# A change to a kernel

A Trainium2 kernel in Tile. Each change is traced through the code before it is run; then its result is given, and at the end why.

## The inputs

From the reference program:

~~~python
D_MODEL = 1024
BATCH = 1
SEQ = 2048
DEPTH = 1
DEC_BATCH = 8
DEC_SEQ = 16
PAST_LEN = 2048
CHUNK = 64
RET_HEADS = 4
RET_DK = 128
RET_DV = 128
RET_THETA = 10000.0
RET_W = RET_HEADS * RET_DV
SWA_HEADS = 8
SWA_KV_HEADS = 2
SWA_HD = 64
SWA_REP = SWA_HEADS // SWA_KV_HEADS
SWA_WINDOW = 128
SWA_NB = SWA_WINDOW // CHUNK
SWA_ROT_DIM = SWA_HD // 4
SWA_THETA = 500000.0
SWA_W = SWA_HEADS * SWA_HD
MIX_W = RET_W + SWA_W
D_FF = 4 * D_MODEL
PROJ_SPLITS = (RET_HEADS * RET_DK, RET_HEADS * RET_DK, RET_W, RET_W, SWA_W, SWA_KV_HEADS * SWA_HD, SWA_KV_HEADS * SWA_HD)
PROJ_OFFSETS = tuple(int(o) for o in np.cumsum(PROJ_SPLITS)[:-1])
PROJ_W = int(sum(PROJ_SPLITS))
ALPHA = (2.0 * DEPTH) ** 0.25
BETA = (8.0 * DEPTH) ** -0.25
LN_EPS = 1e-5
GN_EPS = 1e-5
NEG_INF = -1e30
kernel_name = "hybrid_retention_swa_streaming_step"
_drawn_inputs = setup_inputs
def setup_inputs(seed: int = 0) -> dict:
    key = jax.random.key(seed)
    ks = jax.random.split(key, 16)
    win = min(SWA_WINDOW, PAST_LEN)
    f32 = jnp.float32
    return {
        "x_prompt": jax.random.normal(ks[0], (BATCH, SEQ, D_MODEL), f32),
        "x_sample": jax.random.normal(ks[1], (DEC_BATCH, DEC_SEQ, D_MODEL), f32),
        "cache_swa_k": jax.random.normal(ks[2], (DEPTH, DEC_BATCH, win, SWA_KV_HEADS, SWA_HD), f32),
        "cache_swa_v": jax.random.normal(ks[3], (DEPTH, DEC_BATCH, win, SWA_KV_HEADS, SWA_HD), f32),
        "state_ret": 0.5 * jax.random.normal(ks[4], (DEPTH, DEC_BATCH, RET_HEADS, RET_DK, RET_DV), f32),
        "w_in": jax.random.normal(ks[5], (DEPTH, D_MODEL, PROJ_W), f32) * D_MODEL ** -0.5,
        "ret_gn_w": 1.0 + 0.02 * jax.random.normal(ks[6], (DEPTH, RET_W), f32),
        "swa_sinks": 0.5 * jax.random.normal(ks[7], (DEPTH, SWA_HEADS), f32),
        "w_out": jax.random.normal(ks[8], (DEPTH, MIX_W, D_MODEL), f32) * (MIX_W ** -0.5) * BETA,
        "ln1_w": 1.0 + 0.02 * jax.random.normal(ks[9], (DEPTH, D_MODEL), f32),
        "ln1_b": 0.02 * jax.random.normal(ks[10], (DEPTH, D_MODEL), f32),
        "w_up": jax.random.normal(ks[11], (DEPTH, D_MODEL, D_FF), f32) * D_MODEL ** -0.5,
        "w_down": jax.random.normal(ks[12], (DEPTH, D_FF, D_MODEL), f32) * (D_FF ** -0.5) * BETA,
        "ln2_w": 1.0 + 0.02 * jax.random.normal(ks[13], (DEPTH, D_MODEL), f32),
        "ln2_b": 0.02 * jax.random.normal(ks[14], (DEPTH, D_MODEL), f32),
    }
def setup_inputs(seed=0):
    import zlib
    import numpy as np
    out = dict(_drawn_inputs(seed))
    spreads = {}
    factors = {'ret_gn_w': 23.077,
     'swa_sinks': 64.0,
     'ln1_w': 2.733,
     'ln1_b': 2.766,
     'ln2_w': 7.536,
     'ln2_b': 7.888,
     'cache_swa_k': 2.799}
    for name, (base, spread) in spreads.items():
        noise = np.random.default_rng([zlib.crc32(name.encode()), seed]).standard_normal(out[name].shape)
        drawn = base * np.exp(spread * noise) if base else spread * noise
        out[name] = __import__('jax').numpy.asarray(drawn.astype(out[name].dtype))
    for name, factor in factors.items():
        out[name] = (out[name] * factor).astype(out[name].dtype)
    return out
~~~

## The kernel

This version passes the check below. Parts that the changes do not touch are left out, as marked.

~~~python
import math
from contextlib import ExitStack
import concourse.bass as bass
import concourse.tile as tile
from concourse import mybir
from concourse._compat import with_exitstack
F32 = mybir.dt.float32
F32R = mybir.dt.float32r
AF = mybir.ActivationFunctionType
ALU = mybir.AluOpType
AX = mybir.AxisListType
P = 128
DM = 1024
KT = 8
NT = 17
SAMPLE = 16
RH = 4
DK = 128
FB = 32
FG = 2
ALPHA = 2.0 ** 0.25
# ... lines 22 to 28 stand in the diff
C_SM = 24
C_TRI = 32
C_BTRI = C_TRI + P
# ... lines 32 to 35 left out
    return math.exp(math.log1p(-(2.0 ** (-5.0 - h))) * e)
MARGIN = 0.3
WARM = 3
# ... lines 39 to 44 stand in the diff
        self.free = {"PE": 0.0, "ACT": 0.0, "DVE": 0.0, "POOL": 0.0, "SP": 0.0, "DMA": 0.0}
        self.wr, self.rd, self.fence = {}, {}, {}
        self.tasks, self.seq, self.clock, self.inside = [], 0, 0.0, False
# ... lines 48 to 51 left out
    def region(ap):
# ... lines 53 to 56 left out
        st = max(1, dims[0][0])
# ... lines 58 to 73 left out
    def ready(self, *aps, eng="PE"):
        out = 0.0
        for ap in aps:
            name, reg = self.region(ap)
            if name:
                out = max(out, self.latest(self.wr, name, reg, eng), self.fence.get(name, 0.0))
        return out
    def soon(self, *aps):
        return self.ready(*aps) + MARGIN
# ... lines 83 to 107 left out
    def last(self, name):
        return max([t for tab in (self.wr, self.rd) for t, _ in tab.get(name, {}).values()] + [0.0])
    def add(self, gen):
        self.seq += 1
        t = [self.now, self.seq, gen, False]
        self.tasks.append(t)
        self.step(t)
        return t
# ... lines 116 to 129 left out
    def until(self, cond):
        n = 0
        while not cond():
# ... lines 133 to 136 left out
            assert n < 20000, "the tasks wait for each other"
@with_exitstack
def tile_layer(ctx: ExitStack, tc: tile.TileContext, A: dict, O: dict):
    nc = tc.nc
    cpool = ctx.enter_context(tc.tile_pool(name="cpool", bufs=1))
    sb = ctx.enter_context(tc.tile_pool(name="sb", bufs=1))
    dpool = ctx.enter_context(tc.tile_pool(name="dpool", bufs=1, space=bass.MemoryType.DRAM))
    psp = ctx.enter_context(tc.tile_pool(name="psp", bufs=1, space=bass.MemoryType.PSUM))
    ctx.enter_context(tc.manual_schedule())
    S = Sched()
# ... lines 147 to 153 left out
    def room(tag, n=1):
        return live[tag] + n <= CAP[tag]
    def take(tag, shape, dt=F32):
        if not room(tag):
            assert not S.inside, f"no room in {tag}"
            S.until(lambda: room(tag))
        live[tag] += 1
        cnt[0] += 1
        t = (psp if tag in PS else sb).tile(shape, dt, tag=tag, bufs=CAP[tag], name=f"{tag}_{ph[0]}_{cnt[0]}")
        name = t.tensor.name if hasattr(t, "tensor") else t.name
        tag_of[name] = tag
        S.fence[name] = min(freed[tag])
        freed[tag].remove(S.fence[name])
        return t
    lent, spare_blocks = [], []
# ... lines 169 to 178 left out
    def drop(*tiles):
        for t in tiles:
            name = t.tensor.name if hasattr(t, "tensor") else t.name
            mine = [u for u in lent if u.tensor.name == name]
            if mine:
                i = (t.offset % DM) // 512
                spare_blocks.append(mine[0][:, 512 * i:512 * i + 512])
                continue
            tag = tag_of.pop(name)
            live[tag] -= 1
            freed[tag].append(S.last(name) + S.ALIEN)
            for tab in (S.wr, S.rd):
                tab.pop(name, None)
    def wait_room(tag, n=1):
        while not room(tag, n):
            yield S.now + 0.3
    def tiny(n, tag="tiny"):
        cnt[0] += 1
        return sb.tile([P, n], F32, tag=tag, bufs=36 if tag == "tiny" else 6, name=f"{tag}_{ph[0]}_{cnt[0]}")
# ... lines 198 to 204 left out
    def matmul(out, lhsT, rhs, start, stop, again=False):
        n = size(rhs)
        cost = max(0.110, n * 0.4167e-3 + 0.0135) if rhs.dtype == F32R else max(0.12, n * 1.67e-3)
        if lhsT.shape[0] == 64 or out.shape[0] == 64:
            cost *= 0.55
        S.run("PE", lambda: nc.tensor.matmul(out, lhsT, rhs, start=start, stop=stop, skip_group_check=again),
              [out], [lhsT, rhs], cost)
    def transpose(out, in_):
        S.run("PE", lambda: nc.tensor.transpose(out, in_, ident), [out], [in_], 0.110)
    def act(out, in_, func, scale=1.0, bias=None, accum=None):
        kw = {"scale": scale}
        if bias is not None:
            kw["bias"] = bias
        if accum is not None:
            kw["accum_out"] = accum
        n = len(aps(scale, bias, accum))
        S.run("ACT", lambda: nc.scalar.activation(out, in_, func, **kw), aps(out, accum), aps(in_, scale, bias),
              0.06 + 0.83e-3 * size(out) + 0.09 * n)
# ... lines 223 to 228 left out
    def copy(out, in_):
        n = size(out)
        ta = S.start_of("ACT", [out], [in_]) + 0.06 + 0.83e-3 * n
        tv = S.start_of("DVE", [out], [in_]) + dcost(out) + 0.3
        (acopy if ta <= tv else vcopy)(out, in_)
# ... lines 234 to 243 left out
    def affine(out, in_, w, b):
        n = size(out)
        ta = S.start_of("ACT", [out], [in_]) + 0.24 + 0.83e-3 * n
        tv = S.start_of("DVE", [out], [in_]) + dcost(out) + 0.3
        if ta <= tv:
            act(out, in_, AF.Identity, scale=w, bias=b)
        else:
            vts(out, in_, w, b, ALU.mult, ALU.add)
# ... lines 252 to 280 left out
    lnT = cpool.tile([P, 16], F32, name="lnT")
# ... lines 282 to 286 left out
    at = [0] * RH
# ... lines 288 to 295 left out
    NF = FB // FG
    LEFT = ("11", "S3", "S2", "S1", "12", "S4", "22")
    kept = [[dpool.tile([P, DM], F32, name=f"kept_{j}_{i}") for i in range(7)] for j in range(NF)]
    kept_d = [[dpool.tile([P, DM], F32, name=f"keptd_{j}_{i}") for i in range(7)] for j in range(max(STR))]
    DOWN = ("11", "S3", "S2", "S1", "22", "12", "S4")
    UP = ("11", "12", "S3", "S2", "S1", "S4", "22")
    LEFT_LOOP = ("11", "S3", "S2", "S1", "12", "S4", "22")
    SIDE = ((0, "11"), (0, "12"), (0, "S2"), (0, "S3"), (0, "S1"), (1, "11"), (0, "S4"), (0, "22"), (1, "12"),
            (1, "S2"), (1, "S3"), (1, "S1"), (1, "S4"), (1, "22"))
    ENDING = ((0, "S1"), (1, "11"), (0, "S4"), (1, "12"), (1, "S2"), (0, "22"), (1, "S1"), (1, "S3"), (1, "S4"),
              (1, "22"))
    def plan(gi):
        out = [("U", 0, "11"), ("U", 0, "12"), ("U", 1, "11"), ("U", 1, "12"), ("U", 2, "11"), ("U", 2, "12"),
               ("U", 0, "S3"), ("U", 0, "S2"),
# ... lines 310 to 319 stand in the diff
        return out
    def left_order(j, made):
        if j == 0:
# ... lines 323 to 325 left out
    wseq = []
    for gi in range(len(GROUPS)):
        wseq += [("raw", (gi, "kv", p), A["wskv"][p]) for p in range(2)]
        wseq += [("raw", (gi, "sq", p), A["wsq"][p]) for p in range(4)]
        wseq += [("raw", (gi, "ret", h, p), A["wret"][h, p]) for h in range(RH) for p in range(4)]
        wseq += [("raw", (gi, "out", nh, p), A["wout"][nh, p]) for nh in range(2) for p in range(4)]
        if gi:
# ... lines 333 to 340 stand in the diff
            made = gi == 0 and j > 0
            up_[j] = [("up", (gi, "up", f), A["wup"][f]) for f in range(2 * j, 2 * j + 2)] if made else []
            up_[j] += [("op", (gi, "op") + jo, None) for jo in left_order(j, made)]
        dn_ = [[("raw", (gi, "dn", f), A["wdn"][f]) for f in range(fg * FG, fg * FG + FG)] for fg in range(NF)]
        wseq += up_[0]
        for j in range(2, NF):
            wseq += dn_[j - 2] + up_[j]
        wseq += dn_[NF - 2] + dn_[NF - 1]
    raws, pieces = {}, {}
    halves = {key[1:]: dpool.tile([2, P, DM], F32, name="halves_" + "_".join(map(str, key[1:])))
              for kind, key, src in wseq
              if kind == "raw" and key[0] == 0 and (key[1] != "dn" or key[2] >= 2 * min(STR[1:]))}
    def weight_loader():
        for kind, key, src in wseq:
# ... lines 355 to 371 left out
    def weight_splitter():
        temps = {}
        for kind, key, src in wseq:
# ... lines 375 to 402 left out
            for i in range(n):
                sl = slice(i * DM // n, (i + 1) * DM // n)
# ... lines 405 to 415 left out
    def first_operands():
        for j in range(2):
# ... lines 418 to 423 left out
            todo = [("11", a11, None), ("12", a12, None), ("S3", None, (a11, a21, ALU.subtract)), ("22", a22, None),
# ... lines 425 to 448 left out
    def right_operands():
# ... lines 450 to 464 left out
        def save(j, o, w):
            yield S.ready(w, eng="SP") - 0.3
            dma(kept_d[j][DOWN.index(o)], w.bitcast(F32))
# ... lines 468 to 473 left out
        for j in range(max(STR)):
            while ph[0] == "0mlp":
                yield S.now + 1.0
            if tag == "raw" and (j == EARLY or late[0]):
# ... lines 478 to 484 stand in the diff
            held[0] -= 2 * (tag == "w")
            for i, t in enumerate(src):
                dma(t, A["wdn"][2 * j + i])
# ... lines 488 to 507 left out
        yield S.ready(h, l, eng="SP") - 0.3
# ... lines 509 to 511 left out
        gi, what, j, o = key
# ... lines 513 to 526 left out
        yield S.ready(r0, r1, eng="DVE")
# ... lines 528 to 543 left out
        yield S.ready(src, eng="ACT")
# ... lines 545 to 551 left out
        yield S.ready(w, eng="SP") - 0.3
# ... lines 553 to 555 left out
    def idle(eng="DVE", slack=SLACK):
# ... lines 557 to 568 left out
        if key in stores:
            finish(stores.pop(key))
        if key in owner:
# ... lines 572 to 574 left out
    xraws, xblocks, xcount, xissued = {}, {}, {}, set()
    xlist = [(gi, b) for gi, tiles in enumerate(GROUPS) for b in range((len(tiles) + 2) // 3)]
    def x_part(gi, b, p):
        w = P * len(GROUPS[gi][3 * b:3 * b + 3])
        off = (sum(len(g) for g in GROUPS[:gi]) + 3 * b) * P * DM
# ... lines 580 to 587 stand in the diff
        xraws[gi, b, p] = r
        xissued.add((gi, b, p))
    def x_first():
# ... lines 591 to 595 left out
    def x_loader():
        for gi, b in xlist[1:]:
            while open_x[0] < gi:
# ... lines 599 to 603 left out
        for gi, b in xlist:
# ... lines 605 to 621 left out
        for kk in range(2):
            drop(*xblocks.pop((gi, b, kk)))
    open_x = [0]
    def mm3(ps, lh, ll, rh, rl, first, last, again=False):
# ... lines 626 to 635 left out
        yield S.ready(t, eng="POOL")
        gtt(r, t, mhalf, ALU.pow)
        yield S.ready(r, eng="DVE") - 0.3
# ... lines 639 to 641 left out
        yield S.ready(sums, eng="DVE")
# ... lines 643 to 650 left out
        yield S.ready(v, eng="DVE")
# ... lines 652 to 672 left out
    def load_last_ln():
        wb = [[take("y", [P, 512]) for _ in range(2)] for _ in range(2)]
        for i in range(2):
            for nh in range(2):
                dma(wb[i][nh], A["ln"][2 + i][512 * nh:512 * nh + 512].partition_broadcast(P))
        return wb
# ... lines 679 to 688 left out
    def kv_task(t, si, ps, kTall, vall):
# ... lines 690 to 696 left out
        yield S.ready(krf, eng="DVE")
        rope_small(kr, 2, t, kb[:, P:2 * P])
        if t >= NT - 2:
            nm = "p" if t == NT - 2 else "s"
# ... lines 701 to 704 left out
        yield from wait_room("rt")
        tp = take("rt", [P, P])
# ... lines 707 to 710 left out
    def sq_task(t, ps, qT):
        yield from wait_room("u3")
        qs = take("u3", [P, 8, 64])
        qf = qs.rearrange("p h d -> p (h d)")
        act(qf, ps, AF.Copy, scale=0.125)
        drop(ps)
        yield S.ready(qf, eng="DVE")
        yield from wait_room("xT")
        qb = take("xT", [P, 256])
        rope_small(qs, 8, t, qb)
        drop(qb)
        yield S.soon(qf)
        yield from wait_room("rt")
        tp = take("rt", [P, 4, P])
        for j in range(4):
            transpose(tp[:, j, :], qf[:, P * j:P * j + P])
        drop(qs)
        nb = 8 if t == SAMPLE else 2
        copy(qT.rearrange("p (c j t) -> p c j t", c=nb, j=4), tp.rearrange("p j (c t) -> p c j t", c=nb))
# ... lines 730 to 772 stand in the diff
                vtt(den[:, cs], den[:, cs], es[:, cs], ALU.add)
                vrecip(rec[:, cs], den[:, cs])
                for g in range(2):
                    r = rec[:, 4 * c + 2 * g:4 * c + 2 * g + 2].unsqueeze(2).broadcast_to([P, 2, hi - lo])
                    vtt(pb[g][:, :, sl], pb[g][:, :, sl], r, ALU.mult)
            yield S.soon(*pb)
            while not (room("sw", 2) and room("u3", 2)):
                yield S.now + 0.3
            ph_, pts = take("sw", [P, 2, 2 * P]), [take("u3", [P, 3, 2 * P]) for g in range(2)]
            hq = P if t > 0 else 64
            for hp in range(2):
                for g in range(2):
                    transpose(ph_[0:hq, g, P * hp:P * hp + P], pb[g][:, hp, P:P + hq])
            for g in range(2):
                while not room("sw"):
                    yield S.now + 0.3
                pt = take("sw", [P, 2, 2 * P])
                for c in range(2):
                    for hp in range(2):
                        if whole[c] is not None:
                            transpose(pt[:, c, P * hp:P * hp + P], pb[g][:, hp, 256 * c:256 * c + P])
                drop(pb[g])
                c0 = 0 if t > 0 else 1
                copy(pts[g][:, c0:2, :], pt[:, c0:2, :])
                copy(pts[g][0:hq, 2, :], ph_[0:hq, g, :])
# ... lines 798 to 806 stand in the diff
                        matmul(pv[c][gs, :], vall[:, slot[t] - 1 + c, gs], pts[g][:, c, :], True, not half[c])
            for c in range(2):
                for g, gs in enumerate(gsl):
# ... lines 810 to 815 stand in the diff
            drop(*pv)
    def swa_sample_task(ti, si, sq_tasks, qTs, kTall, vall, mix):
        while not sq_tasks[ti] or not sq_tasks[ti][3]:
            yield S.now + 0.5
        qT = qTs[ti]
        for hb in range(2):
            yield from wait_room("u3", 5)
            kt, cv, vn = take("u3", [P, 4, 144]), take("u3", [P, 4, P]), take("u3", [32, 4, P])
            dma(kt[:, :, 0:128], A["ck"][4 * hb:4 * hb + 4].rearrange("b p k -> p b k"))
            dma(cv, A["cv"][4 * hb:4 * hb + 4].rearrange("b k f -> k b f"))
            ks = si * P + 64 * hb
            vcopy(kt[:, :, 128:144], kTall[:, ks:ks + 64].rearrange("p (b t) -> p b t", b=4))
            gzero(vn)
            yield S.ready(vn, eng="SP")
            for i in range(4):
                b = 4 * hb + i
                dma(vn[0:16, i, :], vall[16 * b:16 * b + 16, si, :])
            yield S.soon(kt, cv, vn, qT)
            for pr in range(2):
# ... lines 835 to 838 left out
                for i in range(2):
                    b = 4 * hb + 2 * pr + i
                    for g in range(2):
                        gs = slice(64 * g, 64 * g + 64)
                        matmul(ps[gs, i, :], qT[gs, 64 * b:64 * b + 64], kt[gs, 2 * pr + i, :], True, True)
                mx, nm, den, es, rec = tiny(2), tiny(2), tiny(2), tiny(2), tiny(2)
# ... lines 845 to 866 left out
                pts = take("u3", [P, 4, P])
# ... lines 868 to 871 left out
                yield from wait_room("sw")
# ... lines 873 to 880 left out
                for g in range(2):
                    gs = slice(64 * g, 64 * g + 64)
# ... lines 883 to 888 left out
    def ret_task(t, h, ps, rope_t, mix):
# ... lines 890 to 905 left out
        k = r[:, 1].rearrange("p u f -> p (u f)")
        act(vd, v, AF.Copy, scale=cst[:, C_VS + col:C_VS + col + 1])
# ... lines 908 to 913 stand in the diff
        copy(qk, bk[:, 0:2, :])
        yield S.soon(qk)
        sp, op, kv = bk[:, 2, :], bk[:, 3, :], bk[:, 0, :]
        matmul(sp, qk[:, 1, :], qk[:, 0, :], True, True)
        vstt(sm, sp, cst[:, C_KS + col:C_KS + col + 1], btri if smp else tri, ALU.mult, ALU.mult)
        yield S.soon(sm)
        s = state[h]
        alone = t == 0
        if smp:
            matmul(op, sm, v, True, False)
            yield from wait_room("u3", 4)
            hs = [slice(64 * hb, 64 * hb + 64) for hb in range(2)]
# ... lines 926 to 937 left out
            kvs = [take("sw", [P, 512]) for hb in range(2)]
# ... lines 939 to 941 left out
            for hb in range(2):
                matmul(kvs[hb], k[hs[hb], :], vm[hs[hb]].rearrange("p b e -> p (b e)"), True, True)
            drop(qp, vm)
            for hb in range(2):
                so = sold[hb].rearrange("p b e -> p (b e)")
                vstt(so, so, gamma_pow(h, 16), kvs[hb], ALU.mult, ALU.add)
            drop(*kvs)
            yield S.ready(*sold, eng="SP")
            for hb in range(2):
                dma(O["ret_s"][h][:, 4 * hb:4 * hb + 4, :], sold[hb])
            drop(*sold)
# ... lines 953 to 958 stand in the diff
            matmul(kv, k, vd, True, True)
            at[h] = t + 1
        bs, mv = tiny(12, "tiny12"), tiny(2)
        bn_stats(bs[:, 0:6], op)
        bn_aggr(mv, bs[:, 0:6])
        if not smp:
            if alone:
# ... lines 966 to 973 left out
        yield S.soon(sm)
        transpose(bk[:, 1, :], sm)
        drop(bundle)
        act(mix[:, h, :], bk[:, 1, :], AF.Copy, scale=gnh[:, h:h + 1])
        drop(bk)
    def ln1_task(ti, n, z, wt, bt, st, R, made, part):
        mv = tiny(2)
        bn_aggr(mv, st.rearrange("p (c x) -> p c x", c=2))
        r = yield from rstd_task(mv[:, 1:2], LN_EPS)
        nb = tiny(1)
        vstt(nb, mv[:, 0:1], -1.0, r, ALU.mult, ALU.mult)
# ... lines 985 to 991 stand in the diff
        key = ti // 2
        def put(name, src):
            h, l = (x[:, :, o:o + w] for x in R[name])
            yield S.ready(src, eng="ACT")
# ... lines 996 to 1017 stand in the diff
                    part[key, 3 + kk] = S.add(put("11" if kk == 0 else "21", t))
                    made.add((key, 0, kk))
                elif kk == 0:
                    while (key, 0, 0) not in made or not part[key, 3][3]:
                        yield S.now + 0.3
                    t1 = part[key, 0]
                    vtt(t1, t, t1, ALU.subtract)
                    puts.append(S.add(put("T1", t1)))
                    part[key, 2] = t
                else:
                    puts.append(S.add(put("22", t)))
                    t1, t4, t3 = part[key, 0], part[key, 1], part[key, 2]
                    vtt(t3, t, t3, ALU.subtract)
                    puts.append(S.add(put("T3", t3)))
                    while (key, 0, 1) not in made or not (puts[0][3] and part[key, 4][3]):
                        yield S.now + 0.3
                    yield S.ready(t3, eng="DVE")
                    vtt(t1, t, t1, ALU.subtract)
                    puts.append(S.add(put("T2", t1)))
                    yield S.ready(t1, eng="DVE")
                    vtt(t4, t4, t1, ALU.subtract)
# ... lines 1039 to 1048 stand in the diff
            yield from idle()
            vtt(z[i], z[i], wt[:, 512 * i:512 * i + 512], ALU.mult)
    def alpha_task(*ts):
# ... lines 1052 to 1057 left out
    def shift_task(z, bt, scaled, base):
        while not all(t[3] for t in scaled):
            yield S.now + 0.3
        for i in range(2):
            yield from idle("DVE", 0.3)
            if i and base is not None:
                vtt(z[i], z[i], base, ALU.subtract)
            else:
                vtt(z[i], z[i], bt[:, 512 * i:512 * i + 512], ALU.add)
    def sum_task(y, out):
        yield S.ready(y, eng="ACT")
        act(y, y, AF.Copy, accum=out)
    def ln2_task(t, z, wt, bt, st, ends, sums):
        while not all(t[3] for t in sums):
            yield S.now + 0.2
        yield from norm_task(z, wt, bt, st, 9.0 if ends else 0.4, not ends)
        for nh in (1, 0):
# ... lines 1075 to 1086 stand in the diff
    def relu2(c, clipped):
        ta = S.start_of("ACT", [c], [c]) + (2 - clipped) * (0.06 + 0.83e-3 * size(c))
        if ta < S.start_of("DVE", [c], [c]) + dcost(c) + 0.2:
# ... lines 1090 to 1094 left out
    def split_task(c, f, v, W, n, hT):
        while f not in hT and not room("u3", 2):
# ... lines 1097 to 1101 left out
        parts = [(slice(a, b), hh[:, o:o + b - a], hl[:, o:o + b - a]) for a, b, o in cuts]
        yield S.ready(c, eng="ACT")
        for sl, h, l in parts:
            acopy(h, c[:, sl])
        yield S.ready(hh, eng="DVE")
        for sl, h, l in parts:
# ... lines 1108 to 1110 left out
        yield S.ready(ps, eng="ACT")
# ... lines 1112 to 1117 left out
        yield S.ready(ps, eng="DVE")
# ... lines 1119 to 1129 left out
        yield S.ready(ps, eng="ACT")
# ... lines 1131 to 1163 left out
        yield S.ready(a21, eng="DVE")
# ... lines 1165 to 1168 left out
        yield S.ready(a21, eng="DVE")
# ... lines 1170 to 1190 left out
        while not all(t[3] for t in tasks):
# ... lines 1192 to 1194 left out
    def norm_end(tasks, ts):
        while not all(t[3] for t in tasks):
            yield S.now + 0.3
        drop(*ts)
    def finish(*tasks):
        S.until(lambda: all(t[3] for t in tasks))
    E, turn, taken, at_pair, late = None, [0], [], [0], [False]
# ... lines 1202 to 1206 left out
    ps = take("mm", [P, 512])
# ... lines 1208 to 1214 left out
    for gi, tiles in enumerate(GROUPS):
# ... lines 1216 to 1218 left out
        slot = {t: i + 1 for i, t in enumerate(sorted(tiles))}
        def proj(ti, keys, width, last_w, last_x):
            return proj_side([ti], keys, width, last_w, last_x)[0]
        def proj_side(tis, keys, width, last_w, last_x):
            per = DM // width
            pss = [take("mm" if not i or not room("sw") else "sw", [P, width]) for i in range(len(tis))]
            b = tis[0] // 3
            for k in range(0, KT, per):
                for ti, ps in zip(tis, pss):
                    o = (ti % 3) * P
                    for kt in range(k, k + per):
                        hw, lw = weight(keys[k // per])
# ... lines 1231 to 1240 left out
        pss = [take("sw", [P, 256]) for _ in range(3)]
        kv_tasks = []
        for p in range(4):
            for ti in range(3):
# ... lines 1245 to 1249 left out
                if p == 3 and ti == 0:
                    kTall, vall = take("kvln", [P, 7 * P]), take("kvln", [P, 7, P])
# ... lines 1252 to 1256 left out
        for ti in range(3, n):
            kv_tasks.append(S.add(kv_task(tiles[ti], slot[tiles[ti]], proj(ti, keys, 256, ti == n - 1, False), kTall, vall)))
        ph[0] = f"{gi}sq"
        mixr = [None] * n
        mixs, qTs, sq_tasks = [None] * n, [None] * n, [None] * n
        keys = [(gi, "sq", p) for p in range(4)]
        swa = []
        for ti, t in enumerate(tiles):
            ps = proj(ti, keys, 512, ti == n - 1, False)
            if ti == 0:
                finish(*kv_tasks)
                if gi < len(GROUPS) - 1:
                    i = slot[max(t for t in tiles if t != SAMPLE)]
                    dma(carry[gi][:, 0, :], kTall[:, i * P:i * P + P])
                    dma(carry[gi][:, 1, :], vall[:, i, :])
            qTs[ti] = take("y", [P, 512])
            mixs[ti] = take("y", [P, 4, P])
            sq_tasks[ti] = S.add(sq_task(t, ps, qTs[ti]))
            if ti == 0:
                swa = [S.add(swa_task(tiles, slot, sq_tasks, qTs, kTall, vall, mixs))]
        ph[0] = f"{gi}ret"
        rope = take("xT", [P, 6, P])
# ... lines 1279 to 1290 stand in the diff
            keys = [(gi, "ret", h, p) for p in range(4)]
            if h == 2 and SAMPLE in tiles:
                finish(*swa)
                ti = tiles.index(SAMPLE)
                swa.append(S.add(swa_sample_task(ti, slot[SAMPLE], sq_tasks, qTs, kTall, vall, mixs[ti])))
            for tis in [[ti] for ti in range(n - 2)] + ([[n - 2, n - 1]] if gi == 1 else [[n - 2], [n - 1]]):
# ... lines 1297 to 1300 left out
                pss = proj_side(tis, keys, 512, tis[-1] == n - 1, h == RH - 1 and (ti % 3 == 2 or tis[-1] == n - 1))
                for ti, ps in zip(tis, pss):
# ... lines 1303 to 1311 left out
        lw, lb = load_ln()
        R, made, part = {}, set(), {}
# ... lines 1314 to 1316 left out
        for ui, u in enumerate(units):
            nh, ti = u
            t = tiles[ti]
            if ui + 1 < len(units):
                stage_mix(units[ui + 1])
            finish(mts[u])
            ps = take("mm", [P, 512])
            for kt in range(KT):
                key = (gi, "out", nh, kt // 2)
                hw, lw_ = weight(key)
                mh, ml = boxes[u][kt // 4]
                o = (kt % 2) * 512
# ... lines 1329 to 1335 stand in the diff
            drop(ps)
            if not nh:
                stats[ti] = cpool.tile([P, 12], F32, tag=f"st{ti}", bufs=1, name=f"st_{gi}_{ti}")
            bn_stats(stats[ti][:, 6 * nh:6 * nh + 6], z[ti][nh])
            if ui == n // 2 and gi:
                late[0] = True
            if nh:
# ... lines 1343 to 1346 left out
                ln_tasks[ti] = S.add(ln1_task(ti, n, z[ti], lw, lb, stats[ti], R, made, part))
        ph[0] = f"{gi}mlp"
        W = P * n // 2
        hT, up_tasks, ln2_tasks = {}, {}, []
# ... lines 1351 to 1361 left out
        def bank(wide=False):
# ... lines 1363 to 1367 left out
        def up_unit(j, order):
            tasks = up_tasks[j] = []
            banks, s1, s2, s4, t4 = {}, [], [], [], None
            whole = j < STR[gi]
# ... lines 1372 to 1374 left out
            def add(gen):
                tasks.append(S.add(gen))
                return tasks[-1]
            def sink(u, v):
                def keep(c):
# ... lines 1380 to 1382 left out
            def ready(o):
                if o in ("11", "12"):
                    return all((c, 3 + (o == "12")) in part and part[c, 3 + (o == "12")][3] for c in pairs)
                return all((c, 1) in made for c in pairs)
# ... lines 1387 to 1396 left out
            for o in order:
                if o == "11":
                    t1 = add(keep_task(go(o, "a", True), W, s1))
# ... lines 1400 to 1405 left out
                elif o == "S2":
                    finish(t1)
                    t2 = add(keep_task(go(o, "a", False), W, s2))
                elif o == "S1":
                    finish(t2)
                    t4 = add(keep_task(go(o, "a", False), W, s4))
                    if "d" in banks:
                        add(add_task(s4, banks["d"][:, 0:W], False, sink(1, 1), now))
                elif o == "S4":
                    finish(t4)
                    add(direct_task(go(o, "a", False), W, sink(0, 1)))
                else:
                    S.until(lambda: len(s4) > 1)
# ... lines 1419 to 1425 stand in the diff
            for c in pairs:
                ps = bank()
                sl = slice(P * c, P * c + P)
                for i, (t, (wh, wl)) in enumerate(zip(ts, ws)):
                    mm3(ps, t[:, 0, sl], t[:, 1, sl], wh, wl, i == 0, i == 1)
                if o in E:
                    if p == 0:
                        acopy(E[o][c], ps)
                    else:
                        vtt(E[o][c], E[o][c], ps, ALU.add)
                else:
                    v, nh = {"12": (0, 0), "S4": (0, 1), "22": (1, 0), "S1": (1, 1)}[o]
# ... lines 1438 to 1448 left out
        def downs(fs, last):
# ... lines 1450 to 1453 left out
            banks, sts, sums = {}, {}, {}
# ... lines 1455 to 1469 left out
            for k, (ti, nh) in enumerate(items):
# ... lines 1471 to 1475 left out
                if gi:
                    finish(combines[ti // 2])
                vtt(y, y, ps, ALU.add)
                drop(ps)
                if last:
                    if not nh:
                        sts[ti] = tiny(12, "tiny12") if ends else tiny(2)
                    if ends:
                        bn_stats(sts[ti][:, 6 * nh:6 * nh + 6], y)
                    else:
                        sums.setdefault(ti, []).append(S.add(sum_task(y, sts[ti][:, nh:nh + 1])))
# ... lines 1487 to 1492 stand in the diff
                    pass
        def shift():
            return [S.add(shift_task(z[ti], lb, ln_tasks, z[ti + 1][1] if gi and ti % 2 == 0 else None))
                    for ti in range(n)]
        if not gi:
# ... lines 1498 to 1503 left out
            for j in range(2, NF):
# ... lines 1505 to 1507 left out
                dn = downs((2 * j - 4, 2 * j - 3), False)
# ... lines 1509 to 1516 left out
                drain(dn, u)
            open_x[0] = gi + 1
            lw, lb = load_last_ln()
            drain(downs(range(2 * NF - 4, 2 * NF), True))
            S.add(norm_end(ln2_tasks, lw + lb))
            continue
        S.until(lambda: not live["raw"])
        e = [take("raw", [P, 2, 512]) for _ in range(4)] + [take("st", [P, 512])]
        acc = [t[:, i, :] for t in e[:4] for i in range(2)] + [e[4]]
        E = {o: acc[3 * i:3 * i + 3] for i, o in enumerate(("11", "S2", "S3"))}
        us, shifts = {}, []
# ... lines 1528 to 1533 stand in the diff
                us[j] = up_unit(j, [o_ for i_, o_ in SIDE if not i_] if j == STR[gi] else
                                [o_ for w_, j_, o_ in plan(gi) if (w_, j_) == ("U", j)])
            if not shifts and (w, j, o) == ("U", 0, "S3"):
                shifts = shift()
# ... lines 1538 to 1543 stand in the diff
        drain(*last)
        S.until(lambda: lent and all_back())
        kvs, lent[:], spare_blocks[:] = list(lent), [], []
        drop(*kvs)
        lw, lb = load_last_ln()
        dn = downs(range(FB - 4, FB), True)
        finish(*combines)
        drop(*e)
        E = None
        open_x[0] = gi + 1
        drain(dn)
        ends = S.add(norm_end(ln2_tasks, lw + lb))
# ... lines 1556 to 1584 left out
def kernel(**inputs):
# ... lines 1586 to 1590 left out
    I = {k: np.asarray(v) for k, v in inputs.items()}
    x = np.concatenate([I["x_prompt"].reshape(2048, DM), I["x_sample"].reshape(P, DM)], 0)
    xt = []
    for tiles in GROUPS:
# ... lines 1595 to 1625 left out
    feeds, A, O = {}, {}, {}
    for k, a in arrays.items():
        a = np.ascontiguousarray(a)
        feeds[f"in_{k}_dram"] = a
        A[k] = nc.dram_tensor(f"in_{k}_dram", a.shape, _mybir.dt.from_np(a.dtype), kind="ExternalInput").ap()
    for k, s in outs.items():
        O[k] = nc.dram_tensor(f"out_{k}_dram", s, _mybir.dt.float32, kind="ExternalOutput").ap()
# ... lines 1633 to 1635 left out
    R = {k: res[f"out_{k}_dram"] for k in outs}
# ... lines 1637 to 1641 left out
~~~

## The check

Each version is built for the chip and then run in the instruction-level simulator with its race detector on. The run must end, and the outputs must be finite and agree with the reference within bounds. A version can fail by a data race, a semaphore race, a deadlock, NaN or inf, wrong values, a read of memory that it has not written, or a refusal by the build. The simulator fills memory that was never written with NaN and refuses most reads of bytes that still belong to an earlier tile. Tile gives a tile its slot at its first write; tiles of one tag take their slots in the order in which the code first writes them, while other ready work may be reordered; a deadlock over slots is found when the kernel is built.

## Change 1, to the kernel above

~~~diff
--- before.py
+++ after.py
@@ -22,7 +22,7 @@
 LN_EPS = 1e-5
 GN_EPS = 1e-5
 GROUPS = [[0, 1, 2, 3, 4], [5, 6, 7, 8, 9, 10], [16, 11, 12, 13, 14, 15]]
-STR = [0, 14, 14]
+STR = [0, 16, 14]
 EARLY = 8
 AHEAD = 5
 C_KS, C_VS, C_E2 = 0, 8, 16
@@ -39,6 +39,7 @@
 QUIET = 1.0
 XSLACK = 2.5
 SLACK = 1.0
+JOIN = 4.0
 class Sched:
     ALIEN, OWN = 0.2, 0.07
     def __init__(self):
@@ -310,10 +311,10 @@
                ("U", 1, "S3"), ("U", 0, "S1"), ("U", 1, "S2"), ("U", 0, "S4"), ("U", 0, "22"), ("U", 1, "S1"),
                ("U", 1, "S4"), ("U", 1, "22")]
         for p in range(STR[gi] // 2):
-            us = [("U", 2 * p + 2 + i, o) for i, o in SIDE]
+            us = [("U", 2 * p + 2 + i, o) for i, o in SIDE if 2 * p + 2 + i < NF]
             if not p:
                 us = us[2:]
-            if 2 * p + 2 == STR[gi]:
+            if 2 * p + 2 == STR[gi] < NF:
                 us = [u for u in us if u[1] == STR[gi]][:4]
             for i, o in enumerate(DOWN):
                 out += us[len(us) * i // 7:len(us) * (i + 1) // 7] + [("D", p, o)]
@@ -333,8 +334,9 @@
             for w, j, o in plan(gi):
                 wseq += [("op", (gi, "op", j, o), None)] if w == "U" else \
                         [("op", (gi, "dop", 2 * j + i, o), None) for i in range(2)]
-            wseq += [("op", (gi, "op", NF - 2 + i, o), None) for i, o in ENDING]
-            wseq += [("raw", (gi, "dn", f), A["wdn"][f]) for f in range(FB - 4, FB)]
+            if STR[gi] < NF:
+                wseq += [("op", (gi, "op", NF - 2 + i, o), None) for i, o in ENDING]
+                wseq += [("raw", (gi, "dn", f), A["wdn"][f]) for f in range(FB - 4, FB)]
             continue
         up_ = {}
         for j in [0] + list(range(2, NF)):
@@ -478,7 +480,7 @@
                 while ph[0] != "1mlp" or E is None:
                     yield S.now + 1.0
                 tag, held[0] = "w", 4
-            while j > EARLY and at_pair[0] < j - EARLY:
+            while j > EARLY and at_pair[0] < 0.85 * (j - EARLY):
                 yield S.now + 1.0
             yield from space(2)
             src = [take(tag, [P, DM]) for _ in range(2)]
@@ -580,8 +582,9 @@
         if p % 2 == 0:
             yield from wait_room("xT", 2)
             xblocks[gi, b, p // 2] = (take("xT", [P, 4, 384], F32R), take("xT", [P, 4, 384], F32R))
-        tag = "raw" if gi else "u3"
-        yield from wait_room(tag)
+        tag = "u3" if not gi else "w" if STR[gi - 1] == NF else "raw"
+        while not room(tag) or (tag == "w" and len(xraws) > 1):
+            yield S.now + 0.3
         r = take(tag, [P, 2, w])
         src = A["xt"][off + 2 * P * w * p:off + 2 * P * w * (p + 1)]
         dma(r, src.rearrange("(p k t) -> p k t", p=P, k=2))
@@ -730,43 +733,54 @@
         drop(tp)
     def swa_task(tiles, slot, sq_tasks, qTs, kTall, vall, mixs):
         gsl = [slice(0, 64), slice(64, 128)]
-        for ti, t in enumerate(tiles):
-            if t == SAMPLE:
-                continue
-            while not sq_tasks[ti] or not sq_tasks[ti][3]:
-                yield S.now + 0.5
-            qT = qTs[ti]
+        todo = [(ti, t) for ti, t in enumerate(tiles) if t != SAMPLE]
+        def spans(t):
+            return [(0, 192, 0), (64, 256, 192)] if t > 0 else [(128, 192, 128), (128, 256, 256)]
+        def have(ti):
+            return bool(sq_tasks[ti]) and sq_tasks[ti][3]
+        def keys_of(t):
             k0 = (slot[t] - 1) * P
-            win = [(0, 192, 0), (64, 256, 192)] if t > 0 else [(128, 192, 128), (128, 256, 256)]
+            return kTall[:, k0:k0 + 2 * P]
+        def scores(ti, t):
+            out = []
+            for c, (lo, hi, at_) in enumerate(spans(t)):
+                ps = [take("sw", [P, 2, hi - lo]) for g in range(2)]
+                for hp in range(2):
+                    for g, gs in enumerate(gsl):
+                        matmul(ps[g][:, hp, :], qTs[ti][gs, 256 * c + 128 * hp:256 * c + 128 * hp + 128],
+                               keys_of(t)[gs, lo:hi], True, True)
+                out.append(ps)
+            drop(qTs[ti])
+            return out
+        pss = None
+        for i, (ti, t) in enumerate(todo):
+            if pss is None:
+                while not have(ti):
+                    yield S.now + 0.5
+                yield S.soon(qTs[ti], keys_of(t))
+                while not room("sw", 4):
+                    yield S.now + 0.3
+                pss = scores(ti, t)
             whole = [0 if t > 0 else None, 1]
             half = [(1, slice(0, 64)), (0, slice(64, 128)) if t > 0 else None]
             while not room("u3", 2):
                 yield S.now + 0.3
             pb = [take("u3", [P, 2, 3 * P]) for g in range(2)]
             mx, nm, den, es, rec = tiny(8), tiny(8), tiny(8), tiny(8), tiny(8)
-            for c, (lo, hi, at_) in enumerate(win):
-                sl = slice(at_, at_ + hi - lo)
-                yield S.soon(qT, kTall[:, k0:k0 + 2 * P])
-                while not room("sw", 2):
-                    yield S.now + 0.3
-                ps = [take("sw", [P, 2, hi - lo]) for g in range(2)]
-                for hp in range(2):
-                    for g, gs in enumerate(gsl):
-                        matmul(ps[g][:, hp, :], qT[gs, 256 * c + 128 * hp:256 * c + 128 * hp + 128],
-                               kTall[gs, k0 + lo:k0 + hi], True, True)
-                if c:
-                    drop(qT)
+            for c, ps in enumerate(pss):
                 cs = slice(4 * c, 4 * c + 4)
                 for g in range(2):
                     vmax(mx[:, 4 * c + 2 * g:4 * c + 2 * g + 2], ps[g])
                 vstt(nm[:, cs], mx[:, cs], -1.0, nsink[:, 0:4], ALU.mult, ALU.min)
                 vtt(es[:, cs], nm[:, cs], sink[:, 0:4], ALU.add)
+            for c, (ps, (lo, hi, at_)) in enumerate(zip(pss, spans(t))):
+                sl = slice(at_, at_ + hi - lo)
+                cs = slice(4 * c, 4 * c + 4)
                 yield S.ready(nm[:, cs], eng="ACT")
                 for g in range(2):
                     for hp in range(2):
-                        i = 4 * c + 2 * g + hp
-                        act(pb[g][:, hp, sl], ps[g][:, hp, :], AF.Exp, bias=nm[:, i:i + 1],
-                            accum=den[:, i:i + 1])
+                        j = 4 * c + 2 * g + hp
+                        act(pb[g][:, hp, sl], ps[g][:, hp, :], AF.Exp, bias=nm[:, j:j + 1], accum=den[:, j:j + 1])
                 drop(*ps)
                 act(es[:, cs], es[:, cs], AF.Exp)
                 yield S.ready(den[:, cs], es[:, cs], eng="DVE")
@@ -798,9 +812,13 @@
                 drop(pt)
             drop(ph_)
             yield S.soon(*pts)
-            while not room("sw", 2):
+            nxt = todo[i + 1] if i + 1 < len(todo) else None
+            joined = nxt is not None and have(nxt[0]) and S.soon(qTs[nxt[0]], keys_of(nxt[1])) < S.now + JOIN
+            if joined:
+                yield S.soon(qTs[nxt[0]], keys_of(nxt[1]), *pts)
+            while not (room("rt", 2) and room("sw", 4) if joined else room("sw", 2)):
                 yield S.now + 0.3
-            pv = [take("sw", [P, 256]) for c in range(2)]
+            pv = [take("rt" if joined else "sw", [P, 256]) for c in range(2)]
             for c in range(2):
                 for g, gs in enumerate(gsl):
                     if whole[c] is not None:
@@ -810,6 +828,7 @@
                     if half[c]:
                         w, qs = half[c]
                         matmul(pv[c][gs, :], vall[qs, slot[t] - 1 + w, gs], pts[g][qs, 2, :], whole[c] is None, True)
+            pss = scores(*nxt) if joined else None
             drop(*pts)
             for c in range(2):
                 copy(mixs[ti][:, :, 64 * c:64 * c + 64], pv[c].rearrange("p (j t) -> p j t", j=4))
@@ -908,6 +927,7 @@
         yield S.soon(r)
         yield from wait_room("rt")
         bk = take("rt", [P, 4, P])
+        yield S.fence[bk.tensor.name] + 0.1
         transpose(bk[:, 0, :], q)
         transpose(bk[:, 1, :], k)
         qk = a.rearrange("p x u f -> p x (u f)")
@@ -953,6 +973,8 @@
         else:
             while at[h] != t:
                 yield S.now + 0.3
+            if not alone:
+                yield S.soon(s)
             matmul(op, sm, v, True, alone)
             if not alone:
                 matmul(op, qk[:, 0, :], s, False, True)
@@ -985,7 +1007,8 @@
         yield S.ready(nb, eng="ACT")
         for half in z:
             act(half, half, AF.Identity, scale=r, bias=nb)
-        odd = ti == n - 1 and n % 2
+        odd_group = n % 2
+        odd = ti == n - 1 and odd_group
         roles = ((0, 0, 64), (1, 64, 128)) if odd else ((ti % 2, 0, P),)
         o = P * (ti // 2)
         w = 64 if odd else P
@@ -996,22 +1019,26 @@
             acopy(h, src)
             yield S.ready(h, eng="DVE")
             vtt(l, src, h.bitcast(F32), ALU.subtract)
-        puts = []
+        puts, mine = [], []
+        if roles[-1][0] == 0:
+            part[key, "other"] = mine
         for kk in range(2):
             yield S.soon(z[kk])
             yield from wait_room("sw")
             tp = take("sw", [P, 4, P])
             for j in range(4):
                 transpose(tp[:, j, :], z[kk][:, P * j:P * j + P])
+            while not (room("y") or odd_group and room("u3")):
+                yield S.now + 0.3
+            whole = take("u3" if odd_group and room("u3") else "y", [P, 4, P])
+            mine.append(whole)
+            yield S.ready(tp, eng="ACT")
+            for j in range(4):
+                k = 4 * kk + j
+                affine(whole[:, j, :], tp[:, j, :], lnT[:, k:k + 1], lnT[:, 8 + k:9 + k])
+            drop(tp)
             for role, c0, c1 in roles:
-                yield from wait_room("y")
-                t = take("y", [P, 4, w])
-                yield S.ready(tp, eng="ACT")
-                for j in range(4):
-                    k = 4 * kk + j
-                    affine(t[:, j, :], tp[:, j, c0:c1], lnT[:, k:k + 1], lnT[:, 8 + k:9 + k])
-                if role == 1 and kk == 1:
-                    drop(tp)
+                t = whole[:, :, c0:c1]
                 yield S.ready(t, eng="DVE")
                 if role == 0:
                     part[key, kk] = t
@@ -1039,10 +1066,8 @@
                     puts.append(S.add(put("T4", t4)))
                     while not all(p[3] for p in puts):
                         yield S.now + 0.2
-                    drop(t, t3, t1, t4)
+                    drop(*mine, *part.get((key, "other"), ()))
                     made.add((key, 1))
-            if not (roles[-1][0] == 1 and kk == 1):
-                drop(tp)
         while not all((c, 1) in made for c in range((n + 1) // 2)):
             yield S.now + 0.3
         for i in range(2):
@@ -1075,12 +1100,13 @@
             yield S.ready(z[nh], eng="SP")
             dma(O["y"][t][:, 512 * nh:512 * nh + 512], z[nh])
             drop(z[nh])
-    def mix_task(halves, box, last):
+    def mix_task(halves, box, last, kept):
         for half in halves:
-            yield from wait_room("u3", 2)
-            a, b = take("u3", [P, 4, P], F32R), take("u3", [P, 4, P], F32R)
+            tag = kept or "u3"
+            yield from wait_room(tag, 2)
+            a, b = take(tag, [P, 4, P], F32R), take(tag, [P, 4, P], F32R)
             split(a, b, half)
-            if last:
+            if last or kept:
                 drop(half)
             box.append((a, b))
             yield S.now
@@ -1279,12 +1305,16 @@
         dma(rope[:, 0:n, :], A["rope"][goff:goff + n].rearrange("t p c -> p t c"))
         ret_tasks = {}
         units = [(nh, ti) for nh in range(2) for ti in (0, 1, 2, 4, 3, 5)[:n]]
+        keep = ("y", "y", "u3", "y", "u3") if n == 5 else None
         boxes, mts, xrs = {}, {}, {}
         def stage_mix(u):
             nh, ti = u
             finish(*[ret_tasks[h, ti] for h in range(RH)])
-            boxes[u] = []
-            mts[u] = S.add(mix_task((mixr[ti], mixs[ti]), boxes[u], nh == 1))
+            if nh and keep:
+                boxes[u], mts[u] = boxes[0, ti], mts[0, ti]
+            else:
+                boxes[u] = []
+                mts[u] = S.add(mix_task((mixr[ti], mixs[ti]), boxes[u], nh == 1, keep and keep[ti]))
             xrs[u] = take("y", [P, 512])
             dma(xrs[u], A["xn"][tiles[ti]][:, 512 * nh:512 * nh + 512])
         for h in range(RH):
@@ -1329,7 +1359,7 @@
                 mm3(ps, mh[:, kt % 4, :], ml[:, kt % 4, :], hw[:, o:o + 512], lw_[:, o:o + 512], kt == 0, kt == KT - 1)
                 if ti == units[-1][1] and kt % 2:
                     done_with(key)
-                if kt % 4 == 3:
+                if kt % 4 == 3 and (nh or not keep):
                     drop(mh, ml)
             z[ti][nh] = xrs[u]
             vstt(z[ti][nh], xrs[u], ALPHA, ps, ALU.mult, ALU.add)
@@ -1419,7 +1449,7 @@
                     add(add_task(s2, go(o, "d", False), True, sink(1, 0), now))
                 yield
         def down_product(p, o):
-            at_pair[0] = p
+            at_pair[0] = p + DOWN.index(o) / 7
             js = (2 * p, 2 * p + 1)
             S.until(lambda: all(o in ops[j] for j in js))
             ts, ws = [ops[j].pop(o) for j in js], [weight((gi, "dop", j, o)) for j in js]
@@ -1487,6 +1517,12 @@
                 if last and nh:
                     ln2_tasks.append(S.add(ln2_task(t, z[ti], lw, lb, sts[ti], ends, sums.get(ti, []))))
                 yield
+        def last_norm_task(t, zs, wt, bt, combined):
+            while not combined[3]:
+                yield S.now + 0.3
+            st = tiny(2)
+            sums = [S.add(sum_task(zs[nh], st[:, nh:nh + 1])) for nh in range(2)]
+            yield from ln2_task(t, zs, wt, bt, st, False, sums)
         def drain(*gens):
             for g in gens:
                 for _ in g:
@@ -1528,6 +1564,8 @@
         turn, taken = [0], [0] * NF
         for w, j, o in plan(gi):
             if w == "D":
+                if j == NF // 2 - 1:
+                    open_x[0] = gi + 1
                 down_product(j, o)
                 continue
             if j not in us:
@@ -1538,6 +1576,15 @@
                 S.add(lend_norm(shifts, lw, lb))
             next(us[j])
         combines = [S.add(combine_task(c, z, E)) for c in pairs]
+        if STR[gi] == NF:
+            kvs, lent[:], spare_blocks[:] = list(lent), [], []
+            drop(*kvs)
+            lw, lb = load_last_ln()
+            S.add(norm_end(combines, e))
+            ln2_tasks += [S.add(last_norm_task(tiles[ti], z[ti], lw, lb, combines[ti // 2])) for ti in range(n)]
+            S.add(norm_end(ln2_tasks, lw + lb))
+            E = None
+            continue
         last = us[NF - 2], up_unit(NF - 1, [o for i, o in ENDING if i])
         for i, _ in ENDING:
             next(last[i])
~~~

### Trace

1. Hunks in order.
- `STR[1]` goes from 14 to 16 = `NF` (32 // 2); `kept_d` and `right_operands` now run j = 0..15. `JOIN` is a new constant.
- `plan`: U entries with index ≥ `NF` are filtered; the cut needs `STR[gi] < NF`. `wseq`: ENDING and raw "dn" only below `NF`.
- `right_operands`: pacing by `0.85 * (j - EARLY)`; `at_pair` becomes fractional.
- `x_part`: group 2's x staging takes tag "w".
- `swa_task`: four score tiles "sw" at once; `pv` in "rt" when joined; next scores issued early.
- `ret_task`: two new yields.
- `ln1_task`: `whole` [P,4,P] in "y" or "u3", dropped through `mine` and `"other"`.
- `mix_task`, `stage_mix`, out loop: splits kept across nh for n == 5.
- `last_norm_task`, `open_x`, early exit for `STR[gi] == NF`.

2. Plan for group 1. p = 0..7. At p = 6, `us` holds U14 and U15, all 14 SIDE entries, since `16 < 16` fails the cut. At p = 7 indices 16 and 17 are filtered, `us` is empty, only D7 remains. Does `SIDE if not i_ ... if j == STR[gi]` fire? j never reaches 16. `wseq` is built from the same `plan(gi)`, so order of weights matches order of use. Group 2 (14 < 16) keeps the cut, ENDING and raw dn 28..31.

3. `halves` filter: `2 * min(STR[1:])` is min(16, 14) × 2 = 28, as before; group 2 still finds dn 28..31.

4. `kept_d[14]`, `kept_d[15]`: written by `save` in `right_operands` over `range(max(STR))`, source `A["wdn"][2*j+i]`, top index 31 < FB = 32. Can the pacing block for ever? j = 15 needs `at_pair ≥ 5.95`, reached at p = 6 ("11", 6.0); it is consumed at p = 7. j = 9 needs 0.85, reached at p = 0, "S4" (6/7 = 0.857), consumed at p = 4. Each threshold falls before its consumer. The loader's wait for a saved operand is in left-out lines.

5. `x_part`, gi = 2: `r` is [P,2,384] fp32, 3072 B per partition, inside a "w" slot that already holds [P,DM] fp32, 4096 B. `len(xraws) > 1` caps the pieces waiting in `xraws` at two. `open_x[0] = gi + 1` at `j == 7` fires only for group 1 (group 2 has p ≤ 6). The xT blocks it takes also serve as R; `wait_room("xT", 2)` holds them until R is released. Whether "w" minus the slots so held starves D7's two weights depends on `CAP`, left out.

6. `scores`. Each tile [P,2,192] fp32 is 1536 B, one bank; for t = 0 widths are 64 and 128. g = 0 uses rows 0:64, g = 1 rows 64:128, each with its own tile, so the two row tiles never share a bank. `keys_of(t)[gs, lo:hi]` equals the old `k0 + lo:k0 + hi`. `room("sw", 4)` needs `CAP["sw"] ≥ 4`: the old code held `ph_`, `pt` and, in the main flow, three "sw" tiles at `pss`; that shows 3, the fourth is unseen. `mx`, `nm`, `es` for c = 0, 1 are written in the first loop, read in the second at the same `cs`. The rename to `j` keeps `i` intact for `todo[i + 1]`.

7. Softmax then transposes: `drop(*ps)` frees two banks per c, so `ph_` and `pt` find room. Joined path: `room("rt", 2) and room("sw", 4)` is tested, then `pv` is taken and `scores(*nxt)` runs with no yield between, so no `take` asserts. Is a PV accumulation group disturbed? `pv` tiles sit in "rt" banks, scores in "sw" banks, and the scores follow the last stop matmul. The Trainium skill, "PSUM — Partial Sum Buffer", limits a `first_mm` clear to the output's own bank. On the last trip `nxt` is None and `pv` uses "sw". `qTs[nxt]` is read only after `have` is true, and dropped once, in `scores`.

8. Waiting cycle over "rt"? While waiting the task holds `pts` ("u3") and no PSUM. If `CAP["rt"]` is 2 and "u3" is short, this cycles; the caps are unseen.

9. `ret_task`: `yield S.fence[...]` now lies between `take("rt")` and the first write of `bk`. Two tasks could take in one order and write in another. Slots are given at first write and `live` bounds the count, so no slot is overdrawn. After `at[h] == t`, only this task advances `at[h]`, so the yield before reading `s` lets no other writer in.

10. `ln1_task`, n = 5. ti = 0: roles ((0,0,P),), `"other"` = `mine`, two tiles appended. ti = 1 at kk = 1 drops its two and ti 0's two, after waiting on `(key, 0, 1) in made` and all puts. ti = 4: roles end with role 1, no "other" at key 2; `mine` holds both `whole` tiles, role 0 reads columns 0:64, role 1 updates in place columns 0:64 or 64:128 as before on separate tiles. In-place `vtt(t1, t, t1)` waits for `part[key, 3][3]`, the put of the same columns. Each tile is dropped exactly once. `affine` reads `tp` from ACT or DVE on one bank; Tile orders same-bank pairs of engines, and the tile is fully written by four transposes.

11. Kept splits: at nh = 0 `last or kept` drops each half after `split`; `drop(mh, ml)` is skipped for nh = 0 and done at nh = 1 for kt = 3, 7. Units for n = 5 are (0,1,2,4,3); `keep[ti]` covers 0..4. Count per "y" unit: four tiles kept against the halves freed; 12 "y" and 8 "u3" stay live at the turn, plus five `z[ti][0]` and new `xrs`. These fall as nh = 1 proceeds, and `ln1_task` falls back between "u3" and "y". A shortfall would end the build in the `until` assert; `CAP` is unseen.

12. Early exit. `all_back()` is not awaited before `drop(*kvs)`. Are lent blocks still live? They serve up-phase operands; every D product pops and consumes `ops`, and D7 is issued before this point. A later `drop` of a lent piece would find `mine` empty and fail `tag_of.pop`; the users are left out. `E = None` follows `S.add(combine_task(c, z, E))`, whose argument keeps the dict. `norm_end(combines, e)` returns four "raw" tiles only after the combines. `last_norm_task` waits on `combined[3]`, then `sum_task` writes `st[:, 0]` and `st[:, 1]` before `ln2_task` reads them, the `ends` False form. `lw + lb` are passed by value and dropped after `ln2_tasks`.

13. Weighing. No printed line gives a certain fault. Possible ones, in order: a build-time stall over room (steps 6, 8, 11), then an early drop of `kvs` (step 12); all turn on unseen caps or users. The riskiest new access is the ln2 read of `z` after the combines, closed by `while not combined[3]`. The forecast is a pass.

Verdict before the run: it passes the check (chance of passing: 66 in 100).

### Result

The version passed the check.

## Why change 1 passed

A near version failed with a data race:

~~~text
PsumBankConflict: PSUM bank conflict (core 0): PE WRITE(rt_0ret_136_1031) and the earlier PE WRITE(rt_0ret_136_1031) both use PSUM bank 7, partitions 0-31, and nothing orders them: the earlier instruction is PE instruction #328 and engine PE is only synchronized with PE instructions through #313. PSUM collision: two Tensor Engine matmuls from different row tiles (stationary operands at SBUF partitions 0 and 64, tiling mode 64x64) write the same PSUM bank quadrant (partitions 0-63 and 0-63) without ordering. The PE array runs different row tiles of one tiling mode concurrently; on trn2 this is NRT error 1004 (PSUM_COLLISION) at 4 or more fp32 columns per matmul and silently wrong sums at 1-2  [cut]
~~~

From that version to this one:

~~~diff
--- before.py
+++ after.py
@@ -817,20 +817,21 @@
             if joined:
                 yield S.soon(qTs[nxt[0]], keys_of(nxt[1]), *pts)
-            while not (room("rt") and room("sw", 4)) if joined else not room("sw"):
+            while not (room("rt", 2) and room("sw", 4) if joined else room("sw", 2)):
                 yield S.now + 0.3
-            pv = take("rt" if joined else "sw", [P, 2, 256])
-            parts = [(c, g, slice(0, P), whole[c], c) for c in range(2) for g in range(2) if whole[c] is not None]
-            parts += [(c, g, half[c][1], half[c][0], 2) for c in range(2) for g in range(2) if half[c]]
-            begun = set()
-            for k, (c, g, ks, w, p_) in enumerate(parts):
-                gs = gsl[g]
-                matmul(pv[gs, c, :], vall[ks, slot[t] - 1 + w, gs], pts[g][ks, p_, :], g not in begun,
-                       k >= len(parts) - 2, True)
-                begun.add(g)
+            pv = [take("rt" if joined else "sw", [P, 256]) for c in range(2)]
+            for c in range(2):
+                for g, gs in enumerate(gsl):
+                    if whole[c] is not None:
+                        matmul(pv[c][gs, :], vall[:, slot[t] - 1 + c, gs], pts[g][:, c, :], True, not half[c])
+            for c in range(2):
+                for g, gs in enumerate(gsl):
+                    if half[c]:
+                        w, qs = half[c]
+                        matmul(pv[c][gs, :], vall[qs, slot[t] - 1 + w, gs], pts[g][qs, 2, :], whole[c] is None, True)
             pss = scores(*nxt) if joined else None
             drop(*pts)
             for c in range(2):
-                copy(mixs[ti][:, :, 64 * c:64 * c + 64], pv[:, c, :].rearrange("p (j t) -> p j t", j=4))
-            drop(pv)
+                copy(mixs[ti][:, :, 64 * c:64 * c + 64], pv[c].rearrange("p (j t) -> p j t", j=4))
+            drop(*pv)
     def swa_sample_task(ti, si, sq_tasks, qTs, kTall, vall, mix):
         while not sq_tasks[ti] or not sq_tasks[ti][3]:
~~~

The easiest place to break is the PV product in `swa_task`, which change 1 moves into "rt" when joined. For t > 0 the two half matmuls of each g read different row tiles: `half` gives `slice(0, 64)` for c = 0 and `slice(64, 128)` for c = 1, and both write the same `gs` partitions. The near version took one tile, `[P, 2, 256]` fp32, 2048 B per partition, one bank for both c. Its message reports two PE writes to "rt_0ret_136_1031" in bank 7, with stationary operands at SBUF partitions 0 and 64 and outputs on partitions 0-63; likely the g = 0 halves of c = 0 and c = 1.

The rule comes from the message and agrees with the Trainium skill, "PSUM — Partial Sum Buffer": different row tiles of one tiling mode may not write one bank quadrant at once, software must order them, and the chip raises error 1004 at 4 or more fp32 columns per matmul. Queue order alone does not separate them.

The guard is `pv = [take("rt" if joined else "sw", [P, 256]) for c in range(2)]`, backed by `room("rt", 2)`. Two live tiles get two banks, and within one `pv[c]` both half matmuls use the same `qs` and write different quadrants. The kernel before the change had the same per-c split in "sw". A chip run: not run.

The trace in hindsight. Step 6 tested the row-tile rule for the score tiles only. Step 7 cleared `pv` against `first_mm` but never asked about the halves at `slice(0, 64)` and `slice(64, 128)`, the access the near version broke; step 13 named the ln2 read as riskiest instead.

Step 6 is right in "that shows 3, the fourth is unseen": the `[P, 256]` `pss` line shows `CAP["sw"]` ≥ 3, and the pass shows 4. It is false in saying that `mx` is read in the second loop: `vstt(nm[:, cs], mx[:, cs], -1.0, nsink[:, 0:4], ALU.mult, ALU.min)` reads it in the first, and the second reads only `nm` and `es` of the three. Step 2's outcome holds, but its reason is off: at p = 6 the cut already fails because `2 * p + 2` is 14 and `STR[1]` is 16.

Steps 4, 5, 8, 11 and 12 rested on left-out lines (`CAP`, the loader, users of `lent`). The pass settles them for this schedule: no stall over "sw", "rt", "u3", "y" or "w", and no failing drop after `drop(*kvs)`.

To carry over. When a change moves or packs PSUM outputs of 64-row matmuls, list each matmul's stationary start partition and output bank and quadrant, and check that different row tiles of one tiling mode writing the same partitions land in separate PSUM tiles or are ordered by a wait or an explicit drain.
